# A change to a kernel

A Trainium2 kernel in raw Bass. Each change is traced through the code before it is run; then its result is given, and at the end why.

## The inputs

From the reference program:

~~~python
D_MODEL = 1024
BATCH = 1
SEQ = 512
DEPTH = 1
N_MIXERS = 2
POOL_EXPAND = 2
D_POOL = POOL_EXPAND * D_MODEL
POOL_WINDOWS = (2, 4, 8, 16)
N_POOL_GROUPS = len(POOL_WINDOWS)
POOL_GROUP = D_POOL // N_POOL_GROUPS
HEAD_DIM = 64
N_HEADS = D_MODEL // HEAD_DIM
N_KV = 4
HPG = N_HEADS // N_KV
D_ATT = N_HEADS * HEAD_DIM
D_KV = N_KV * HEAD_DIM
N_BRANCH = 3
CMP_BLOCK = 32
CMP_STRIDE = 16
CMP_HIDDEN = 4 * HEAD_DIM
SEL_BLOCK = 64
SEL_TOPN = 8
WINDOW = 256
Q_BLOCK = 64
NSA_SPLITS = (D_ATT, D_KV, D_KV, D_KV, D_KV, D_KV, D_KV, D_ATT, N_BRANCH * N_HEADS)
NSA_VALUE_SLOTS = (2, 4, 6)
D_NSA_IN = sum(NSA_SPLITS)
N_POOL_LAYERS = (DEPTH + N_MIXERS - 1) // N_MIXERS
N_NSA_LAYERS = DEPTH // N_MIXERS
DN_ALPHA = (2.0 * DEPTH) ** 0.25
DN_BETA = (8.0 * DEPTH) ** -0.25
LN_EPS = 1e-5
NEG_INF = -1e30
FORCE_SCORE = 1e9
CHUNK = 64
MIX_WIDTH = D_MODEL
CONV_W = MIX_WIDTH // 2
LRU_W = MIX_WIDTH - CONV_W
N_CONV_HEADS = 8
N_LRU_HEADS = 8
CONV_HD = CONV_W // N_CONV_HEADS
def setup_inputs(seed=0):
    out = dict(first_inputs(seed))
    for name, value in second_inputs(seed + 1).items():
        if name != "x":
            out[name + "_2"] = value
    return out
def setup_inputs(seed=0):
    import zlib
    import numpy as np
    out = dict(_drawn_inputs(seed))
    spreads = {}
    factors = {'pool_scale': 8.0,
     'norm1_g_2': 5.534,
     'conv_b_b_2': 3.409,
     'b_r_2': 21.672,
     'b_i_2': 8.0,
     'gn_a_2': 52.439,
     'gn_b_2': 59.463,
     'norm2_g_2': 25.721,
     'final_g_2': 25.55}
    for name, (base, spread) in spreads.items():
        noise = np.random.default_rng([zlib.crc32(name.encode()), seed]).standard_normal(out[name].shape)
        drawn = base * np.exp(spread * noise) if base else spread * noise
        out[name] = __import__('jax').numpy.asarray(drawn.astype(out[name].dtype))
    for name, factor in factors.items():
        out[name] = (out[name] * factor).astype(out[name].dtype)
    return out
~~~

## The kernel

This version passes the check below. Parts that the changes do not touch are left out, as marked.

~~~python
import concourse.bass as bass
from concourse import mybir
from contextlib import ExitStack
P = 128
T = 512
NT = T // P
DM = 1024
KD = DM // P
WINDOWS = (2, 4, 8, 16)
NG = len(WINDOWS)
GC = 4
PAD = 16
NKP = NG * GC
ADA_W = 512
ADA_K = KD // 2
PAIRS = (2, 3, 3, 2)
PAIR0 = (0, 2, 5, 8, 10)
NPAIR = 12
ADA_RING = 2
ADA_ACC = 3
W_OUT2_ORDER = (0, 1, 2, 4, 5, 6, 7, 3)
FIRST_LATER = 6
FETCH = 128
DVE_SLOT, ACT_SLOT = 13, 104
WSLOTS = 4
NIN = NG * 8
NWO = 16
NRES = 6
NSEQ = NIN + NWO - NRES
FIRST2 = NIN + NWO
NJ = 4
XR, GR, GCT, XA, GB = range(5)
HEADS = 8
TOPK = 16
NKEYS = 128
DKH = 64
RING = 8
PLACES = (32, 40, 48, 108, 116, 124, 132, 148)
LATER = 4
STEPS = NT * HEADS
SLOTS = HEADS * TOPK
LN_EPS = 1e-5
EPS = 1e-6
ALPHA = 2.0 ** 0.25
LOWEST = -3.0e38
C_C, C_SCALE = 0, 8
C_CONVA, C_CONVB = 24, 36
C_CBB, C_BR, C_BI, C_LAM, C_GNA, C_GNB, NPAR = 52, 56, 60, 64, 68, 72, 76
def mixers_and_peer(nc, x, xT, par, ln_g, ln_b, w_in, w_grp, w_out, w_ada, b_ada, norm1, w_in2,
                    w_r, w_i, w_out2, norm2, w_q, keysT, experts, final_g, out):
    f32, u32, f32r = mybir.dt.float32, mybir.dt.uint32, mybir.dt.float32r
    ALU, ACT, AX = mybir.AluOpType, mybir.ActivationFunctionType, mybir.AxisListType
    with ExitStack() as ctx:
        def sb(name, shape, dt=f32):
            return ctx.enter_context(nc.sbuf_tensor(name, shape, dt))
        def sem(name):
            return ctx.enter_context(nc.semaphore(name))
        XRES = (nc.sbuf_base + 31) // 32 * 32
        xres = sb("xres", [P, NT, DM])
        ada = sb("ada", [P, 6, DM])
        LNW = (nc.sbuf_base + 31) // 32 * 32
        lnw = sb("lnw", [P, 2, DM])
        ident = sb("ident", [P, P])
# ... lines 64 to 68 left out
        stats = sb("stats", [P, 17])
# ... lines 70 to 72 left out
        KB = 256
        ARENA = (nc.sbuf_base + 31) // 32 * 32
        arena = sb("arena", [P, 156 * KB])
        def view(kb, n):
            at = int(kb * KB)
            return arena[:, at:at + n]
        def parts(name, kb, slots, n):
            t = nc.alloc_sbuf_tensor_at(name, [P, slots, 2, n], f32r, offset=ARENA + int(kb * 1024))
            return t
# ... lines 82 to 114 left out
        wq = view(0, KD * DM).rearrange("p (k f) -> p k f", k=KD)
        outb = view(76, DM)
        diag = view(56, RING * P).rearrange("p (r f) -> p r f", r=RING)
        h2 = view(92, NT * DM).rearrange("p (t f) -> p t f", t=NT)
        cur = lnw[:, 1, 0:2 * NKEYS].rearrange("p (c n) -> p c n", c=2)
        cand = lnw[:, 1, 256:512].rearrange("p (a b) -> p a b", a=TOPK)
        gate, dots, acts = (lnw[:, 1, 512 + 32 * i:544 + 32 * i].rearrange("p (e n) -> p e n", e=2) for i in range(3))
        idxf = lnw[:, 1, 608:624]
        keys = view(144, HEADS * NKEYS).rearrange("p (h n) -> p h n", h=HEADS)
        h2T = lnw[:, 0, :].rearrange("p (k f) -> p k f", k=KD)
        qT = ada[:, 0, 0:2 * P].rearrange("p (a t) -> p a t", a=2)
        hot = ada[:, 0, 256:768].rearrange("p (k c a) -> p k c a", k=TOPK, c=2)
        rest = ada[:, 0, 768:1024]
# ... lines 128 to 130 left out
        def slot(n):
            return view(PLACES[n % RING], 2 * DM)
        def hl_of(n):
            if NSEQ <= n < FIRST2:
                i = n - NSEQ
                return wres_hl[:, i, :, :] if i < 4 else wres2_hl[:, i - 4, :, :]
            r = n % WSLOTS
            if r < WSLOTS - 1:
                return w_hl[:, r, :, :]
            return w_hl_lnw[:, :, :] if n < NSEQ else w_hl_top[:, :, :]
        def raw_of(n):
            if NSEQ <= n < FIRST2:
                i = n - NSEQ
                return view((76 + 8 * i if i < 4 else 60 + 8 * (i - 4)) + 4, DM)
            r = n % WSLOTS
            if r < WSLOTS - 1:
                return view(32 + 8 * r + 4, DM)
            return lnw[:, 1, :] if n < NSEQ else view(152, DM)
        def raw_arrival(n):
            if n < NSEQ:
                return raw_arr[n % WSLOTS], 16 * (n // WSLOTS + 1)
            if n < FIRST2:
                return res_arr[n - NSEQ], 16
            return raw2_arr[n % WSLOTS], 16 * ((n - FIRST2) // WSLOTS + 1)
        def mm_count(n):
            return n + 1 if n < NSEQ else n + 1 - NRES
        def ada_bank(p):
            if p >= PAIR0[NG]:
                return ps[6 + p - PAIR0[NG]]
            g = max(g for g in range(NG) if PAIR0[g] <= p)
            return ps[4 + p - PAIR0[g]]
        topv = sb("topv", [P, 2, TOPK])
        topi = sb("topi", [P, 2, TOPK], u32)
        topf = sb("topf", [P, 2, TOPK])
        best = sb("best", [P, TOPK])
        bpos = sb("bpos", [P, TOPK], u32)
        ab = sb("ab", [P, TOPK, 2], u32)
        abf = sb("abf", [P, TOPK, 2])
        iota16 = sb("iota16", [P, TOPK])
        top1 = sb("top1", [P, 1])
        esum = sb("esum", [P, 1])
        tanhs = sb("tanhs", [P, 2, TOPK])
        idx = sb("idx", [P, 2, TOPK], u32)
        ps = [ctx.enter_context(nc.psum_tensor(f"ps{i}", [P, T], f32)) for i in range(8)]
# ... lines 175 to 213 left out
        rn_ready = sem("rn_ready")
        h2n_ready = sem("h2n_ready")
        y2_mm, y2_read, h2_ready, h2_tr, h2T_ready = map(
            sem, ("y2_mm", "y2_read", "h2_ready", "h2_tr", "h2T_ready"))
        q_mm, q_copied, score_mm, score_ready = map(sem, ("q_mm", "q_copied", "score_mm", "score_ready"))
        arr = [sem(f"arr{r}") for r in range(RING)]
        slot_free = sem("slot_free")
        pool_go = sem("pool_go")
        vec_go = sem("vec_go")
        best_ready, half_tanh, idx_ready = map(sem, ("best_ready", "half_tanh", "idx_ready"))
        dots_done, gelu_done, diag_ready = map(sem, ("dots_done", "gelu_done", "diag_ready"))
        tile_mm, tile_read = sem("tile_mm"), sem("tile_read")
        out_ready, out_stored, outb_free = sem("out_ready"), sem("out_stored"), sem("outb_free")
        COLUMNS = {None: slice(0, T), 0: slice(0, P), 1: slice(P, T)}
        def root_of(n):
            return rn if n % 2 == 0 else den
        def score_out(h, c):
            return ps[6 + c][:, h % 2 * NKEYS:(h % 2 + 1) * NKEYS]
        block = ctx.enter_context(nc.Block())
        def row_on_all(row):
            return row.rearrange("(a n) -> a n", a=1).to_broadcast([P, DM])
        @block.sync
        def _(sp):
            def load_chunk(n):
                if n < NSEQ:
                    if n >= WSLOTS:
                        sp.wait_ge(w_mm, n - WSLOTS + 1)
                elif n >= FIRST2 + WSLOTS:
                    sp.wait_ge(w_mm, mm_count(n - WSLOTS))
                if n < NIN:
                    src = w_in[n // 8, n % 8, :, :]
                elif n < FIRST2:
                    src = w_out[n - NIN, :, :]
                else:
                    src = w_in2[(n - FIRST2) // 5, (n - FIRST2) % 5, :, :]
                sp.dma_start(raw_of(n), src).then_inc(raw_arrival(n)[0], 16)
            for k in range(0, KD, 2):
                sp.dma_start(xT_s[:, k:k + 2, :], xT[k * P:(k + 2) * P, :].rearrange("(k p) t -> p k t", p=P)).then_inc(xT_in[k // 2], 16)
                if k == 0:
                    load_chunk(0)
                    sp.dma_start(pars[:, :], par).then_inc(par_in, 16)
            for n in range(1, NIN + 6):
                load_chunk(n)
            sp.wait_ge(yin_ready, NKP)
            for n in range(NSEQ, NSEQ + 4):
                load_chunk(n)
            load_chunk(NIN + 6)
            sp.wait_ge(grp_mm, NKP)
            for t in range(NT):
                sp.dma_start(xres[:, t, :], x[t * P:(t + 1) * P, :]).then_inc(x_in, 16)
            for n in range(NIN + 7, NSEQ):
                load_chunk(n)
            sp.wait_ge(ada_acc, 2 * NPAIR)
            for n in range(NSEQ + 4, FIRST2):
                load_chunk(n)
            sp.wait_ge(w_mm, 40)
            sp.dma_start(lnw[:, 0, :], row_on_all(ln_g)).then_inc(ln_in, 16)
            sp.dma_start(lnw[:, 1, :], row_on_all(ln_b)).then_inc(ln_in, 16)
            sp.wait_ge(w_mm, NSEQ)
            for n in range(FIRST2, FIRST2 + WSLOTS - 1):
                load_chunk(n)
            sp.wait_ge(yout_mm, NT)
            load_chunk(FIRST2 + WSLOTS - 1)
            sp.wait_ge(bd_zero, 2)
            for e in range(2):
                r = slice(64 * e, 64 * e + 64)
                sp.dma_start(bdr[r, :, r], w_r[e, :, :, :]).then_inc(bd_in, 16)
                sp.dma_start(bdi[r, :, r], w_i[e, :, :, :]).then_inc(bd_in, 16)
            sp.dma_start(keys.rearrange("p h n -> p (h n)"), keysT).then_inc(keys_in, 16)
            for n in range(FIRST2 + WSLOTS, FIRST2 + 5 * NJ):
                load_chunk(n)
                if n == FIRST2 + 6:
                    sp.wait_ge(h1_tr, NT)
                    sp.dma_start(wout2.rearrange("p k f -> p (k f)"), w_out2).then_inc(wout2_in, 16)
            sp.wait_ge(w_mm, mm_count(FIRST2 + 5 * NJ - 1))
            sp.dma_start(wq.rearrange("p k f -> p (k f)"), w_q).then_inc(wq_in, 16)
            sp.wait_ge(h2_ready, NT)
            sp.dma_start(fing, row_on_all(final_g)).then_inc(fing_in, 16)
            with sp.Fori(0, NT, 1) as t:
                for half in range(2):
                    sp.wait_ge(out_ready, 2 * t + half + 1)
                    c = slice(half * T, (half + 1) * T)
                    sp.dma_start(out[bass.ds(t * P, P), c], outb[:, c]).then_inc(out_stored, 16)
                sp.wait_ge(out_stored, 32 * t + 32)
                sp.sem_inc(outb_free, 1)
        @block.gpsimd
        def _(pool):
            nc.gpsimd.memset(ident[:, :], 0.0).then_inc(consts, 1)
            nc.gpsimd.memset(ones[:, :], 1.0).then_inc(consts, 1)
            nc.gpsimd.iota(iota16[:, :], pattern=[[1, TOPK]], base=0, channel_multiplier=0,
                           allow_small_or_imprecise_dtypes=True).then_inc(consts, 1)
            nc.gpsimd.iota(invcnt[:, :], pattern=[[1, PAD]], base=1, channel_multiplier=0,
                           allow_small_or_imprecise_dtypes=True).then_inc(consts, 1)
            pool.wait_ge(consts, 4)
            nc.gpsimd.affine_select(out=ident[:, :], in_=ident[:, :], compare_op=ALU.not_equal, fill=1.0,
                                    base=0, pattern=[[-1, P]], channel_multiplier=1).then_inc(consts, 1)
            def load_ada(b):
                if b >= ADA_RING:
                    pool.wait_ge(ada_acc, b - ADA_RING + 1)
                pool.dma_start(adaring[:, b % ADA_RING, :, :].rearrange("p k f -> p (k f)"),
                               w_ada[b, :, :]).then_inc(ada_arr[b % ADA_RING], 16)
            def load_grp(g):
                if g:
                    pool.wait_ge(grp_mm, GC * g)
                pool.dma_start(wgrp.rearrange("p c d -> p (c d)"), w_grp[g, :, :]).then_inc(grp_arr, 16)
            pool.wait_ge(x_hi, KD)
            load_ada(0)
            load_ada(1)
            load_grp(0)
            for n in range(6):
                pool.dma_start(ada[:, n, :], row_on_all(b_ada[n * DM:(n + 1) * DM])).then_inc(bada_in, 16)
            pool.dma_start(ntmp, row_on_all(norm1)).then_inc(ntmp_in, 16)
            for b in range(ADA_RING, 2 * NPAIR):
                load_ada(b)
# ... lines 328 to 330 left out
                if b == 2 * PAIR0[2] + 3:
                    pool.wait_ge(ada_added, 4)
                    pool.dma_start(ntmp, row_on_all(norm2)).then_inc(ntmp_in, 16)
            pool.wait_ge(yout_mm, NT)
            nc.gpsimd.memset(bdr, 0.0).then_inc(bd_zero, 1)
            nc.gpsimd.memset(bdi, 0.0).then_inc(bd_zero, 1)
            pool.wait_ge(w_mm, mm_count(FIRST2 + 5 * NJ - 1))
            with pool.Fori(0, STEPS // 2, 1) as i:
                for e in range(2):
                    pool.wait_ge(idx_ready, 2 * i + e + 1)
                    pool.sem_inc(pool_go, 1)
                    for n in range(TOPK):
                        pool.wait_ge(slot_free, 2 * TOPK * i + TOPK * e + n + 1)
                        pool.sem_inc(pool_go, 1)
                        nc.gpsimd.indirect_dma_start(
                            slot(n), None, experts,
                            bass.IndirectOffsetOnAxis(ap=idx[:, e, n:n + 1], axis=0)).then_inc(arr[n % RING], 16)
        @block.tensor
        def _(pe):
            mm = nc.tensor.matmul
            def split_mm(dst, lhs, rhs, first, final):
                mm(dst, lhsT=lhs[0], rhs=rhs[0], start=first, stop=False)
                mm(dst, lhsT=lhs[0], rhs=rhs[1], start=False, stop=False)
                return mm(dst, lhsT=lhs[1], rhs=rhs[0], start=False, stop=final)
            def chunk_mm(dst, w, x_hl, x_ready=None, halves=None):
                for k in range(KD):
                    if x_ready is not None:
                        pe.wait_ge(x_ready, k + 1)
                    if halves is not None and k % (KD // 2) == 0:
                        pe.wait_ge(halves, 2 * NT - 1 + k // (KD // 2))
                    c = slice(k * P, (k + 1) * P)
                    last = split_mm(dst[:, :], (w[:, 0, c], w[:, 1, c]), (x_hl[:, k, 0, :], x_hl[:, k, 1, :]),
                                    k == 0, k == KD - 1)
                last.then_inc(w_mm, 1)
            pe.wait_ge(consts, 5)
            pe.wait_ge(vconsts, 1)
            def sum_ada(p):
                pe.wait_ge(ada_acc, 2 * p + 2)
                mm(ada_bank(p)[:, :], lhsT=ones[:, :], rhs=adaacc[:, p % ADA_ACC, :], start=True,
                   stop=True).then_inc(acc_mm, 1)
            def sum_pairs(g):
                for i in range(PAIRS[g]):
                    pe.wait_ge(z_ready, GC * g + i + 1)
                    sum_ada(PAIR0[g] + i)
# ... lines 375 to 394 left out
            def wout_mm(c, t, first, final):
                bank = ps[4 * (c // 8) + t]
                w = hl_of(NIN + c)
                for i in range(2):
                    k, f = 2 * (c % 8) + i, slice(i * T, (i + 1) * T)
                    tok = slice(t * P, (t + 1) * P)
                    last = split_mm(bank[:, :], (yin_hi[:, k, tok], yin_lo[:, k, tok]), (w[:, 0, f], w[:, 1, f]),
                                    first and i == 0, final and i == 1)
                return last
# ... lines 404 to 419 left out
            def transpose_h1(t):
                pe.wait_ge(h1_ready, t + 1)
                for k in range(KD):
                    bank = ps[t] if k < 4 else ps[4 + t]
                    last = nc.tensor.transpose(bank[:, (k % 4) * P:(k % 4 + 1) * P],
                                               h1tmp[:, t % 2, k * P:(k + 1) * P], ident[:, :])
                last.then_inc(h1_tr, 1)
# ... lines 427 to 436 left out
            def head_means(n):
                pe.wait_ge(sq_ready, n + 1)
                if n >= 2:
                    pe.wait_ge(rn_ready, n - 1)
                if n % 2:
                    pe.wait_ge(sig_ready, n + 1)
                mm(ps[7 - n % 2][:, :], lhsT=headmean[:, :], rhs=(sqb if n % 2 == 0 else sqa)[:, 0:T],
                   start=True, stop=True).then_inc(norm_mm, 1)
            read_by = {XR: xr_copied, GR: gg_ready, GCT: gc_copied, XA: v_ready, GB: ya_ready}
            for j in range(NJ):
                for s in range(5):
# ... lines 448 to 455 left out
                    if s == GR:
# ... lines 457 to 461 left out
                        mm(ps[6][:, :], lhsT=bdi[:, j, :], rhs=cx[:, 0:T], start=True, stop=True).then_inc(gates_mm, 1)
            def wout2_mm(t, half, n):
                bank = ps[(0, 2, 4, 4)[t] + half]
                k = W_OUT2_ORDER[n]
                last = mm(bank[:, :], lhsT=yT[:, t, k, :], rhs=wout2[:, k, half * T:(half + 1) * T],
                          start=n == 0, stop=n == KD - 1)
                if n == KD - 1:
                    last.then_inc(y2_mm, 1)
# ... lines 470 to 489 left out
            def transpose_h2(src, bank):
                for k in range(KD):
                    last = nc.tensor.transpose(ps[bank + k // 4][:, (k % 4) * P:(k % 4 + 1) * P],
                                               src[:, k * P:(k + 1) * P], ident[:, :])
                last.then_inc(h2_tr, 1)
            def query(h, bank):
                for k in range(KD):
                    last = mm(ps[bank][:, 0:P], lhsT=wq[:, k, (h % HEADS) * P:(h % HEADS + 1) * P],
                              rhs=h2T[:, k, :], start=(k == 0), stop=(k == KD - 1))
                last.then_inc(q_mm, 1)
            def score(h):
                for c in range(2):
                    r = slice(DKH * c, DKH * c + DKH)
                    last = mm(score_out(h, c), lhsT=qT[r, h % 2, :], rhs=keys[r, h % HEADS, :],
                              start=True, stop=True)
                last.then_inc(score_mm, 1)
            pe.wait_ge(h2_ready, 1)
            transpose_h2(h2[:, 0, :], 0)
            pe.wait_ge(v_ready, NJ)
            for n in range(2):
                wout2_mm(1, 1, n)
            pe.wait_ge(wq_in, 16)
            pe.wait_ge(keys_in, 16)
            pe.wait_ge(h2T_ready, 2)
            query(0, 0)
            wout2_mm(1, 1, 2)
            pe.wait_ge(q_copied, 1)
            pe.wait_ge(rn_ready, 2 * NJ + 2)
            score(0)
            for n in range(3, 6):
                wout2_mm(1, 1, n)
            pe.wait_ge(yT_ready, 2 * NJ + 2)
            for half in range(2):
                for n in range(6, 8):
                    wout2_mm(1, half, n)
            query(1, 1)
            pe.wait_ge(ya_ready, NJ)
            wout2_mm(2, 0, 0)
            pe.wait_ge(q_copied, 2)
            score(1)
            for half in range(2):
                for n in range(1 - half, 8):
                    wout2_mm(2, half, n)
            pe.wait_ge(y2_read, 2)
            pe.wait_ge(q_copied, 2)
            pe.sem_inc(tile_read, 2)
            def expert_step(t, e, later=False):
                h = e + 2
                for n in range(TOPK):
# ... lines 539 to 546 left out
                    if n == 1:
                        if h == HEADS:
                            pe.wait_ge(h2T_ready, 2 * t + 4)
                        query(h, 2 + h % 2)
                    if n == 5:
                        pe.wait_ge(q_copied, HEADS * t + h + 1)
                        pe.wait_ge(score_ready, 2 * HEADS * t + 2 * (h - 1))
                        score(h)
                    if n == 6 and h == HEADS - 1:
# ... lines 556 to 569 left out
        def _(act):
            def hi_part(n):
                act.wait_ge(*raw_arrival(n))
                nc.scalar.copy(hl_of(n)[:, 0, :], raw_of(n)).then_inc(hi_ready, 1)
# ... lines 574 to 582 left out
            def grp_hi_parts(g, *chunks):
                for c in chunks:
                    act.wait_ge(grp_arr, 16 * g + 16)
                    if g:
                        act.wait_ge(grp_mm, GC * g)
                    nc.scalar.copy(wgrp_hi[:, c, :], wgrp[:, c, :]).then_inc(grp_hi, 1)
                    act.wait_ge(m_ready, GC * g + c + 1)
                    nc.scalar.copy(pooled_hi[:, c, :], pooled[:, c, :]).then_inc(grp_hi, 1)
# ... lines 591 to 613 left out
            def yin_hi_part(c):
                act.wait_ge(yin_ready, c + 1)
                nc.scalar.copy(yin_hi[:, c, :], yin[:, c, :]).then_inc(yin_hi_ready, 1)
# ... lines 617 to 623 left out
            def root_of_squares(row, junk, nth):
                act.wait_ge(row_ready, nth)
                nc.scalar.activation(junk, row, ACT.Square, accum_out=stats[:, 14:15])
                act.drain()
                nc.scalar.activation(stats[:, 14:15], stats[:, 14:15], ACT.Sqrt, scale=1.0 / DM,
                                     bias=stats[:, 15:16]).then_inc(root_ready, 1)
            def h1_hi_part(t):
                act.wait_ge(h1_tr, t + 1)
                for b in range(2):
                    k, tok = slice(4 * b, 4 * b + 4), slice(t * P, (t + 1) * P)
                    nc.scalar.copy(h1T_hl[:, k, 0, tok],
                                   ps[4 * b + t][:, :].rearrange("p (k f) -> p k f", k=4)).then_inc(h1_hi, 1)
# ... lines 636 to 646 left out
            def head_root(n, part=None):
                c = COLUMNS[part]
                act.wait_ge(norm_mm, n + 1)
                if n >= 2:
                    act.wait_ge(yT_ready, n - 1)
                nc.scalar.activation(root_of(n)[:, c], ps[7 - n % 2][:, c], ACT.Sqrt,
                                     bias=stats[:, 15:16]).then_inc(rn_ready, 1)
            def next_hi(i):
                if i + 3 < 5 * NJ:
                    hi_part(FIRST2 + i + 3)
# ... lines 657 to 692 left out
            for part in range(2):
                head_root(2 * NJ - 2, part)
                head_root(2 * NJ - 1, part)
            def copy_h2T(nth, bank):
                act.wait_ge(h2_tr, nth)
                for b in range(2):
                    nc.scalar.copy(h2T[:, 4 * b:4 * b + 4, :],
                                   ps[bank + b][:, :].rearrange("p (k f) -> p k f", k=4)).then_inc(h2T_ready, 1)
            def copy_q(h, bank, nth):
                act.wait_ge(q_mm, nth)
                nc.scalar.copy(qT[:, h % 2, :], ps[bank][:, 0:P]).then_inc(q_copied, 1)
            def copy_score(h):
                act.wait_ge(score_mm, h + 1)
                for c in range(2):
                    nc.scalar.copy(cur[:, c, :], score_out(h, c)).then_inc(score_ready, 1)
            def square_half(row, half, nth):
                act.wait_ge(row_ready, nth)
                c = slice(half * T, (half + 1) * T)
                nc.scalar.activation(junk2[:, c], row[:, c], ACT.Square, accum_out=stats[:, 13 + half:14 + half])
                act.drain()
                if half == 0:
                    nc.scalar.activation(stats[:, 12:13], stats[:, 13:14], ACT.Identity, scale=1.0 / DM,
                                         bias=stats[:, 15:16])
            def root_of_halves():
                act.drain()
                nc.scalar.activation(stats[:, 14:15], stats[:, 14:15], ACT.Sqrt, scale=1.0 / DM,
                                     bias=stats[:, 12:13]).then_inc(root_ready, 1)
            for half in range(2):
                square_half(xres[:, 0, :], half, NT + 1 + half)
            root_of_halves()
            copy_h2T(1, 0)
            copy_q(0, 0, 1)
            copy_score(0)
            copy_q(1, 1, 2)
            act.wait_ge(best_ready, 1)
            nc.scalar.activation(best[:, :], best[:, :], ACT.Tanh, scale=0.5).then_inc(half_tanh, 1)
            act.wait_ge(idx_ready, 1)
            copy_score(1)
            root_of_squares(xres[:, 1, :], junk2, NT + 3)
            def act_step(step, parity, switch=None, row=None, late=None):
                for n in range(TOPK):
                    act.wait_ge(dots_done, step * TOPK + n + 1)
                    nc.scalar.activation(acts[:, parity, n:n + 1], dots[:, parity, n:n + 1], ACT.Gelu).then_inc(gelu_done, 1)
                    if row is not None and n in (1, 2):
                        square_half(outb, n - 1, row)
                    if n == 3:
                        act.wait_ge(best_ready, step + 2)
                        nc.scalar.activation(best[:, :], best[:, :], ACT.Tanh, scale=0.5).then_inc(half_tanh, 1)
                    if n == 4:
                        copy_q(parity, 2 + parity, step + 3)
                    if row is not None and n == 5:
                        root_of_halves()
                    if n == 7:
                        act.wait_ge(score_mm, step + 3)
                        for c in range(2):
                            nc.scalar.copy(cur[:, c, :], score_out(parity, c)).then_inc(score_ready, 1)
                    if n == 10 and switch is not None:
                        copy_h2T(switch + 2, 2)
                    if n == 2 and late is not None:
                        root_of_squares(xres[:, late, :], junk2, NT + 2 + late)
            for e in range(LATER):
                act_step(e, e % 2, late={1: 2, 3: 3}.get(e))
            with act.Fori(0, NT - 1, 1) as t:
                act.wait_ge(h2_tr, t + 1)
                nc.scalar.copy(h2next, h2[:, t + 1, :]).then_inc(h2n_ready, 1)
                for e in range(LATER, LATER + HEADS):
                    act_step(t * HEADS + e, e % 2, t if e == HEADS - 3 else None,
                             t + 2 * NT + 2 if e == HEADS + 1 else None)
            act.wait_ge(h2_tr, NT)
            nc.scalar.copy(h2next, h2[:, NT - 1, :]).then_inc(h2n_ready, 1)
            for e in range(LATER, HEADS):
                act_step((NT - 1) * HEADS + e, e % 2, NT - 1 if e == HEADS - 3 else None)
# ... lines 765 to 769 left out
        def _(dve):
# ... lines 771 to 783 left out
            def lo_part(n):
                dve.wait_ge(hi_ready, n + 1)
                tt(hl_of(n)[:, 1, :], raw_of(n), hl_of(n)[:, 0, :].bitcast(f32), ALU.subtract).then_inc(lo_ready, 1)
# ... lines 787 to 801 left out
            def lam_tail(part):
                if part == 0:
                    dve.wait_ge(lam_exp, 1)
                    ts(lscr[:, 0, :], lscr[:, 0, :], 1.0, None, ALU.add).then_inc(lam_one, 1)
                if part == 1:
                    dve.wait_ge(lam_ln, 1)
                    tt(lscr[:, 0, :], lscr[:, 0, :], lscr[:, 1, :], ALU.add)
                    dve.drain()
                    ts(lrate[:, 0, :], lscr[:, 0, :], -4.0, None, ALU.mult).then_inc(lrate_ready, 1)
                    ts(lrate[:, 1, :], lscr[:, 0, :], -8.0, None, ALU.mult).then_inc(lrate_ready, 1)
# ... lines 812 to 824 left out
            def ada_add(p):
                dve.wait_ge(acc_mm, p + 1)
                q, c = p // 2, slice(p % 2 * ADA_W, (p % 2 + 1) * ADA_W)
                dst = ada[:, q, c]
                dve.wait_ge(bada_in, 96)
                last = tt(dst, ada_bank(p)[:, :], dst, ALU.add)
                if q in (1, 4):
                    dve.wait_ge(ntmp_in, 16 if q == 1 else 32)
                    dve.drain()
                    last = stt(dst, dst, 1.0, ntmp[:, c], ALU.add, ALU.mult)
                last.then_inc(ada_added, 1)
# ... lines 836 to 853 left out
            def yin_lo_part(c):
                dve.wait_ge(yin_hi_ready, c + 1)
                tt(yin_lo[:, c, :], yin[:, c, :], yin_hi[:, c, :].bitcast(f32), ALU.subtract).then_inc(yin_lo_ready, 1)
            def split_grp(g, c):
                for n, (dst, src, hi) in enumerate(((wgrp_lo, wgrp, wgrp_hi), (pooled_lo, pooled, pooled_hi))):
                    dve.wait_ge(grp_hi, 2 * GC * g + 2 * c + n + 1)
                    last = tt(dst[:, c, :], src[:, c, :], hi[:, c, :].bitcast(f32), ALU.subtract)
                last.then_inc(grp_lo, 1)
            def gated(g, d):
                c = GC * g + d
                dve.wait_ge(grp_mm, c + 1)
                dve.wait_ge(z_ready, c + 1)
                stt(yin[:, c, :], ps[d][:, :], pars[:, C_SCALE + c:C_SCALE + c + 1], zs[:, d, :],
                    ALU.mult, ALU.mult).then_inc(yin_ready, 1)
# ... lines 868 to 921 left out
            def first_half(t):
                row = xres[:, t, 0:T]
                stt(row, row, ALPHA, ps[t][:, :], ALU.mult, ALU.add)
                dve.drain()
                nc.vector.bn_stats(lnst[:, t, 0:6], row)
# ... lines 927 to 934 left out
            def inverse_root(col, nth):
                dve.wait_ge(root_ready, nth)
                nc.vector.reciprocal(stats[:, col:col + 1], stats[:, col:col + 1])
                dve.drain()
            def h1_lo_part(t):
                for b in range(2):
                    dve.wait_ge(h1_hi, 2 * t + b + 1)
                    k, tok = slice(4 * b, 4 * b + 4), slice(t * P, (t + 1) * P)
                    tt(h1T_hl[:, k, 1, tok], ps[4 * b + t][:, :].rearrange("p (k f) -> p k f", k=4),
                       h1T_hl[:, k, 0, tok].bitcast(f32), ALU.subtract).then_inc(h1_lo, 1)
            dve.wait_ge(ln_in, 32)
            for t in range(NT):
# ... lines 947 to 956 left out
                inverse_root(13, 2 * t + 1)
                stt(row, row, stats[:, 13:14], lnw[:, 1, :], ALU.mult, ALU.add).then_inc(row_ready, 1)
                dve.drain()
                if t >= 2:
                    dve.wait_ge(h1_tr, t - 1)
                tt(h1, row, ada[:, 1, :], ALU.mult)
                inverse_root(14, 2 * t + 2)
                stt(h1, h1, stats[:, 14:15], ada[:, 0, :], ALU.mult, ALU.add).then_inc(h1_ready, 1)
                if t == 2:
                    h1_lo_part(0)
# ... lines 967 to 972 left out
            def par(col, j):
                return pars[:, col + j:col + j + 1]
            def head_norm(n, part=None):
                j, c = n // 2, COLUMNS[part]
                tiles = slice(c.start // P, c.stop // P)
                y, gn, k = (gg, C_GNB, NJ + j) if n % 2 == 0 else (ya, C_GNA, j)
                dve.wait_ge(rn_ready, n + 1 if part != 1 else n + 3)
                r = root_of(n)[:, c]
                nc.vector.reciprocal(r, r)
                dve.drain()
                stt(yT[:, tiles, k, :], y[:, c].rearrange("p (t f) -> p t f", f=P), par(gn, j),
                    r.rearrange("p (t f) -> p t f", f=P), ALU.mult, ALU.mult).then_inc(yT_ready, 1)
            def next_lo(i):
                if i < 5 * NJ:
                    lo_part(FIRST2 + i)
            def first_h2():
                row, hrow = xres[:, 0, :], h2[:, 0, :]
                for half in range(2):
                    c = slice(half * T, (half + 1) * T)
                    dve.wait_ge(y2_mm, half + 1)
                    last = tt(xtmp[:, c], ps[half][:, :], ada[:, 2, c], ALU.mult)
                    dve.drain()
                    tt(row[:, c], row[:, c], xtmp[:, c], ALU.add).then_inc(row_ready, 1)
                last.then_inc(y2_read, 1)
                dve.drain()
                tt(hrow, row, ada[:, 4, :], ALU.mult)
                inverse_root(14, 2 * NT + 1)
                stt(hrow, hrow, stats[:, 14:15], ada[:, 3, :], ALU.mult, ALU.add).then_inc(h2_ready, 1)
            for j in range(NJ):
                if j:
                    next_lo(5 * j + 2)
                dve.wait_ge(xr_copied, j + 1)
                w = C_CONVB + 4 * j
                c = cx[:, 0:T]
                ts(c, xrp[:, 0:T], pars[:, w:w + 1], par(C_CBB, j), ALU.mult, ALU.add)
                for k in range(1, 4):
                    dve.drain()
# ... lines 1010 to 1018 left out
                u, h, y = iu[:, 0:T], hh[:, 0:T], gg[:, 0:T]
                ts(o, o, 0.0, None, ALU.min).then_inc(om_ready, 1)
                tt(u, u, c, ALU.mult)
                dve.drain()
# ... lines 1023 to 1025 left out
                dve.wait_ge(gc_copied, j + 1)
                tt(vp[:, 2:2 + T], gcs[:, 0:T], ps[XA][:, :], ALU.mult).then_inc(v_ready, 1)
                dve.drain()
                w = C_CONVA + 3 * j
# ... lines 1030 to 1040 left out
                dve.wait_ge(gg_ready, j + 1)
                tt(y, y, h, ALU.mult).then_inc(yb_ready, 1)
                dve.wait_ge(w_mm, NSEQ + 5 * j + GB + 1)
                tt(ca, ca, ps[GB][:, :], ALU.mult).then_inc(ya_ready, 1)
            for part in range(2):
                head_norm(2 * NJ - 2, part)
                head_norm(2 * NJ - 1, part)
            first_h2()
            def h2_piece(t, piece):
# ... lines 1050 to 1056 left out
                if piece == 2:
                    dve.drain()
                    tt(row, row, xtmp, ALU.add).then_inc(row_ready, 1)
                if piece == 3:
                    dve.drain()
                    tt(hrow, row, ada[:, 4, :], ALU.mult)
                if piece == 4:
                    inverse_root(14, 2 * NT + t + 1)
                    stt(hrow, hrow, stats[:, 14:15], ada[:, 3, :], ALU.mult, ALU.add).then_inc(h2_ready, 1)
            cf = cand.rearrange("p a b -> p (a b)")
            def key_piece(c, piece):
                dve.drain()
                if piece == 0:
                    nc.vector.max(topv[:, c, 0:8], cur[:, c, :])
                    dve.drain()
                    nc.vector.max_index(topi[:, c, 0:8], topv[:, c, 0:8], cur[:, c, :])
                if piece == 1:
                    nc.vector.match_replace(rest[:, 0:NKEYS], topv[:, c, 0:8], cur[:, c, :], LOWEST)
                    dve.drain()
                    nc.vector.max(topv[:, c, 8:16], rest[:, 0:NKEYS])
                if piece == 2:
                    nc.vector.max_index(topi[:, c, 8:16], topv[:, c, 8:16], rest[:, 0:NKEYS])
                    dve.drain()
                    ts(topf[:, c, :], topi[:, c, :], float(NKEYS) if c == 0 else 1.0, None, ALU.mult)
            def pair_piece(piece):
                dve.drain()
                if piece == 0:
                    tt(cand, topv[:, 0, :].unsqueeze(2).to_broadcast([P, TOPK, TOPK]),
                       topv[:, 1:2, :].to_broadcast([P, TOPK, TOPK]), ALU.add)
                    dve.drain()
                    nc.vector.max(best[:, 0:8], cf)
                if piece == 1:
                    nc.vector.max_index(bpos[:, 0:8], best[:, 0:8], cf)
                if piece == 2:
                    nc.vector.match_replace(rest, best[:, 0:8], cf, LOWEST)
                    dve.drain()
                    nc.vector.max(best[:, 8:16], rest)
                if piece == 3:
                    nc.vector.max_index(bpos[:, 8:16], best[:, 8:16], rest)
                    nc.vector.tensor_copy(top1[:, :], best[:, 0:1])
                if piece == 4:
                    ts(best[:, :], best[:, :], top1[:, 0:1], None, ALU.subtract).then_inc(best_ready, 1)
                    ts(ab[:, :, 0], bpos[:, :], 4, None, ALU.logical_shift_right)
                    ts(ab[:, :, 1], bpos[:, :], TOPK - 1, None, ALU.bitwise_and)
                    dve.drain()
                    nc.vector.tensor_copy(abf[:, :, :], ab[:, :, :])
            def index_piece(piece, to):
                dve.drain()
                if piece == 0:
                    tt(hot, abf[:, :, :].unsqueeze(3).to_broadcast([P, TOPK, 2, TOPK]),
                       iota16[:, :].unsqueeze(1).unsqueeze(1).to_broadcast([P, TOPK, 2, TOPK]), ALU.is_equal)
                if piece == 1:
                    tt(hot, hot, topf[:, :, :].unsqueeze(1).to_broadcast([P, TOPK, 2, TOPK]), ALU.mult)
                if piece == 2:
                    nc.vector.tensor_reduce(idxf, hot.rearrange("p k c a -> p k (c a)"), AX.X, ALU.add)
                if piece == 3:
                    nc.vector.tensor_copy(idx[:, to, :], idxf).then_inc(idx_ready, 1)
            def gate_piece(piece, to):
                plus, minus = tanhs[:, 0, :], tanhs[:, 1, :]
                if piece == 0:
                    ts(plus, best[:, :], 1.0, None, ALU.add)
                    ts(minus, best[:, :], -1.0, 1.0, ALU.mult, ALU.add)
                    dve.drain()
                    nc.vector.reciprocal(minus, minus)
                if piece == 1:
                    dve.drain()
                    nc.vector.tensor_tensor_reduce(out=plus, in0=plus, in1=minus, scale=1.0, scalar=0.0, op0=ALU.mult,
                                                   op1=ALU.add, accum_out=esum[:, :])
                    dve.drain()
                    nc.vector.reciprocal(esum[:, :], esum[:, :])
                    dve.drain()
                    ts(gate[:, to, :], plus, esum[:, 0:1], None, ALU.mult)
            dve.wait_ge(score_ready, 2)
            for c in range(2):
                for piece in range(3):
                    key_piece(c, piece)
            for piece in range(5):
                pair_piece(piece)
            for piece in range(4):
                index_piece(piece, 0)
            dve.wait_ge(half_tanh, 1)
            gate_piece(0, 0)
            gate_piece(1, 0)
            dve.drain()
            for piece in range(5):
                h2_piece(1, piece)
            dve.wait_ge(score_ready, 4)
            for c in range(2):
                for piece in range(3):
# ... lines 1146 to 1149 left out
            def output(t, piece):
                c = slice(piece % 2 * T, (piece % 2 + 1) * T)
                if piece < 2:
# ... lines 1153 to 1156 left out
                    else:
                        dve.wait_ge(slot_free, (t + 1) * SLOTS + RING)
                    tt(outb[:, c], ps[piece][:, :], ada[:, 5, c], ALU.mult).then_inc(tile_read, 1)
                elif piece < 4:
                    dve.drain()
# ... lines 1162 to 1164 left out
                else:
                    if piece == 4:
                        dve.wait_ge(fing_in, 16)
                        inverse_root(14, t + 3 * NT + 1)
                    stt(outb[:, c], outb[:, c], stats[:, 14:15], fing[:, c], ALU.mult, ALU.mult).then_inc(out_ready, 1)
            beside = {(0, 0): (0, 1), (0, 8): (2, 3), (1, 8): (4, 5)}
            late_h2 = {(0, 1): (2, 0), (0, 4): (2, 1), (0, 10): (2, 2), (1, 0): (2, 3), (1, 8): (2, 4),
# ... lines 1172 to 1225 left out
_OUT = (1, T, DM)
def kernel(**inputs):
# ... lines 1228 to 1231 left out
    def channels(v):
        v = v.reshape(-1, v.shape[-1] // P, P)
        return v.transpose(2, 1, 0).reshape(P, -1)
    def k_major(w):
        return w.reshape(-1, P, w.shape[-1]).transpose(1, 0, 2).reshape(P, -1)
# ... lines 1237 to 1266 left out
    for name, v in arrays.items():
        v = np.ascontiguousarray(v)
        feeds[f"in_{name}"] = v
        args.append(nc.dram_tensor(f"in_{name}", v.shape, mybir.dt.from_np(v.dtype), kind="ExternalInput").ap())
    args.append(nc.dram_tensor("out_x", (T, DM), mybir.dt.float32, kind="ExternalOutput").ap())
# ... lines 1272 to 1275 left out
~~~

## The check

Each version is built for the chip and then run in the instruction-level simulator with its race detector on. The run must end, and the outputs must be finite and agree with the reference within bounds. A version can fail by a data race, a semaphore race, a deadlock, NaN or inf, wrong values, a read of memory that it has not written, or a refusal by the build. The simulator fills memory that was never written with NaN and refuses most reads of bytes that still belong to an earlier tile.

## Change 1, to the kernel above

~~~diff
--- before.py
+++ after.py
@@ -21,7 +21,7 @@
 W_OUT2_ORDER = (0, 1, 2, 4, 5, 6, 7, 3)
 FIRST_LATER = 6
 FETCH = 128
-DVE_SLOT, ACT_SLOT = 13, 104
+DVE_SLOT, ACT_SLOT = 127, 106
 WSLOTS = 4
 NIN = NG * 8
 NWO = 16
@@ -32,6 +32,7 @@
 XR, GR, GCT, XA, GB = range(5)
 HEADS = 8
 TOPK = 16
+EIGHT = 8
 NKEYS = 128
 DKH = 64
 RING = 8
@@ -220,6 +221,7 @@
         slot_free = sem("slot_free")
         pool_go = sem("pool_go")
         vec_go = sem("vec_go")
+        half_tr = sem("half_tr")
         best_ready, half_tanh, idx_ready = map(sem, ("best_ready", "half_tanh", "idx_ready"))
         dots_done, gelu_done, diag_ready = map(sem, ("dots_done", "gelu_done", "diag_ready"))
         tile_mm, tile_read = sem("tile_mm"), sem("tile_read")
@@ -287,7 +289,7 @@
                     sp.dma_start(wout2.rearrange("p k f -> p (k f)"), w_out2).then_inc(wout2_in, 16)
             sp.wait_ge(w_mm, mm_count(FIRST2 + 5 * NJ - 1))
             sp.dma_start(wq.rearrange("p k f -> p (k f)"), w_q).then_inc(wq_in, 16)
-            sp.wait_ge(h2_ready, NT)
+            sp.wait_ge(h2_ready, NT + 1)
             sp.dma_start(fing, row_on_all(final_g)).then_inc(fing_in, 16)
             with sp.Fori(0, NT, 1) as t:
                 for half in range(2):
@@ -337,9 +339,10 @@
             pool.wait_ge(w_mm, mm_count(FIRST2 + 5 * NJ - 1))
             with pool.Fori(0, STEPS // 2, 1) as i:
                 for e in range(2):
-                    pool.wait_ge(idx_ready, 2 * i + e + 1)
-                    pool.sem_inc(pool_go, 1)
                     for n in range(TOPK):
+                        if n % EIGHT == 0:
+                            pool.wait_ge(idx_ready, 4 * i + 2 * e + n // EIGHT + 1)
+                            pool.sem_inc(pool_go, 1)
                         pool.wait_ge(slot_free, 2 * TOPK * i + TOPK * e + n + 1)
                         pool.sem_inc(pool_go, 1)
                         nc.gpsimd.indirect_dma_start(
@@ -503,20 +506,26 @@
                     last = mm(score_out(h, c), lhsT=qT[r, h % 2, :], rhs=keys[r, h % HEADS, :],
                               start=True, stop=True)
                 last.then_inc(score_mm, 1)
-            pe.wait_ge(h2_ready, 1)
-            transpose_h2(h2[:, 0, :], 0)
+            for b in range(2):
+                pe.wait_ge(h2_ready, b + 1)
+                for k in range(4 * b, 4 * b + 4):
+                    last = nc.tensor.transpose(ps[b][:, (k % 4) * P:(k % 4 + 1) * P],
+                                               h2[:, 0, k * P:(k + 1) * P], ident[:, :])
+                last.then_inc(half_tr if b == 0 else h2_tr, 1)
             pe.wait_ge(v_ready, NJ)
-            for n in range(2):
-                wout2_mm(1, 1, n)
+            wout2_mm(1, 1, 0)
             pe.wait_ge(wq_in, 16)
             pe.wait_ge(keys_in, 16)
-            pe.wait_ge(h2T_ready, 2)
-            query(0, 0)
-            wout2_mm(1, 1, 2)
+            for k in range(KD):
+                if k % 4 == 0:
+                    pe.wait_ge(h2T_ready, k // 4 + 1)
+                last = mm(ps[0][:, 0:P], lhsT=wq[:, k, 0:P], rhs=h2T[:, k, :], start=(k == 0), stop=(k == KD - 1))
+            last.then_inc(q_mm, 1)
+            wout2_mm(1, 1, 1)
             pe.wait_ge(q_copied, 1)
             pe.wait_ge(rn_ready, 2 * NJ + 2)
             score(0)
-            for n in range(3, 6):
+            for n in range(2, 6):
                 wout2_mm(1, 1, n)
             pe.wait_ge(yT_ready, 2 * NJ + 2)
             for half in range(2):
@@ -526,6 +535,7 @@
             pe.wait_ge(ya_ready, NJ)
             wout2_mm(2, 0, 0)
             pe.wait_ge(q_copied, 2)
+            pe.wait_ge(score_ready, 2)
             score(1)
             for half in range(2):
                 for n in range(1 - half, 8):
@@ -720,13 +730,15 @@
             for half in range(2):
                 square_half(xres[:, 0, :], half, NT + 1 + half)
             root_of_halves()
-            copy_h2T(1, 0)
+            for b in range(2):
+                act.wait_ge(*((half_tr, 1), (h2_tr, 1))[b])
+                nc.scalar.copy(h2T[:, 4 * b:4 * b + 4, :],
+                               ps[b][:, :].rearrange("p (k f) -> p k f", k=4)).then_inc(h2T_ready, 1)
             copy_q(0, 0, 1)
-            copy_score(0)
             copy_q(1, 1, 2)
             act.wait_ge(best_ready, 1)
             nc.scalar.activation(best[:, :], best[:, :], ACT.Tanh, scale=0.5).then_inc(half_tanh, 1)
-            act.wait_ge(idx_ready, 1)
+            act.wait_ge(idx_ready, 2)
             copy_score(1)
             root_of_squares(xres[:, 1, :], junk2, NT + 3)
             def act_step(step, parity, switch=None, row=None, late=None):
@@ -997,7 +1009,9 @@
                 dve.drain()
                 tt(hrow, row, ada[:, 4, :], ALU.mult)
                 inverse_root(14, 2 * NT + 1)
-                stt(hrow, hrow, stats[:, 14:15], ada[:, 3, :], ALU.mult, ALU.add).then_inc(h2_ready, 1)
+                for half in range(2):
+                    c = slice(half * T, (half + 1) * T)
+                    stt(hrow[:, c], hrow[:, c], stats[:, 14:15], ada[:, 3, c], ALU.mult, ALU.add).then_inc(h2_ready, 1)
             for j in range(NJ):
                 if j:
                     next_lo(5 * j + 2)
@@ -1064,14 +1078,17 @@
                     inverse_root(14, 2 * NT + t + 1)
                     stt(hrow, hrow, stats[:, 14:15], ada[:, 3, :], ALU.mult, ALU.add).then_inc(h2_ready, 1)
             cf = cand.rearrange("p a b -> p (a b)")
-            def key_piece(c, piece):
+            def key_piece(c, piece, score=None):
+                row = cur[:, c, :] if score is None else score[c]
                 dve.drain()
                 if piece == 0:
-                    nc.vector.max(topv[:, c, 0:8], cur[:, c, :])
-                    dve.drain()
-                    nc.vector.max_index(topi[:, c, 0:8], topv[:, c, 0:8], cur[:, c, :])
+                    nc.vector.max(topv[:, c, 0:8], row)
+                    dve.drain()
+                    nc.vector.max_index(topi[:, c, 0:8], topv[:, c, 0:8], row)
                 if piece == 1:
-                    nc.vector.match_replace(rest[:, 0:NKEYS], topv[:, c, 0:8], cur[:, c, :], LOWEST)
+                    replaced = nc.vector.match_replace(rest[:, 0:NKEYS], topv[:, c, 0:8], row, LOWEST)
+                    if score is not None:
+                        replaced.then_inc(score_ready, 1)
                     dve.drain()
                     nc.vector.max(topv[:, c, 8:16], rest[:, 0:NKEYS])
                 if piece == 2:
@@ -1110,7 +1127,22 @@
                 if piece == 2:
                     nc.vector.tensor_reduce(idxf, hot.rearrange("p k c a -> p k (c a)"), AX.X, ALU.add)
                 if piece == 3:
-                    nc.vector.tensor_copy(idx[:, to, :], idxf).then_inc(idx_ready, 1)
+                    nc.vector.tensor_copy(idx[:, to, :], idxf).then_inc(idx_ready, 2)
+            def first_indices(half):
+                r = slice(EIGHT * half, EIGHT * half + EIGHT)
+                ts(ab[:, r, 0], bpos[:, r], 4, None, ALU.logical_shift_right)
+                ts(ab[:, r, 1], bpos[:, r], TOPK - 1, None, ALU.bitwise_and)
+                dve.drain()
+                nc.vector.tensor_copy(abf[:, r, :], ab[:, r, :])
+                dve.drain()
+                tt(hot[:, r], abf[:, r, :].unsqueeze(3).to_broadcast([P, EIGHT, 2, TOPK]),
+                   iota16[:, :].unsqueeze(1).unsqueeze(1).to_broadcast([P, EIGHT, 2, TOPK]), ALU.is_equal)
+                dve.drain()
+                tt(hot[:, r], hot[:, r], topf[:, :, :].unsqueeze(1).to_broadcast([P, EIGHT, 2, TOPK]), ALU.mult)
+                dve.drain()
+                nc.vector.tensor_reduce(idxf[:, r], hot[:, r].rearrange("p k c a -> p k (c a)"), AX.X, ALU.add)
+                dve.drain()
+                nc.vector.tensor_copy(idx[:, 0, r], idxf[:, r]).then_inc(idx_ready, 1)
             def gate_piece(piece, to):
                 plus, minus = tanhs[:, 0, :], tanhs[:, 1, :]
                 if piece == 0:
@@ -1126,14 +1158,19 @@
                     nc.vector.reciprocal(esum[:, :], esum[:, :])
                     dve.drain()
                     ts(gate[:, to, :], plus, esum[:, 0:1], None, ALU.mult)
-            dve.wait_ge(score_ready, 2)
+            dve.wait_ge(score_mm, 1)
             for c in range(2):
                 for piece in range(3):
-                    key_piece(c, piece)
-            for piece in range(5):
-                pair_piece(piece)
-            for piece in range(4):
-                index_piece(piece, 0)
+                    key_piece(c, piece, (score_out(0, 0), score_out(0, 1)))
+            pair_piece(0)
+            pair_piece(1)
+            dve.drain()
+            first_indices(0)
+            pair_piece(2)
+            pair_piece(3)
+            dve.drain()
+            ts(best[:, :], best[:, :], top1[:, 0:1], None, ALU.subtract).then_inc(best_ready, 1)
+            first_indices(1)
             dve.wait_ge(half_tanh, 1)
             gate_piece(0, 0)
             gate_piece(1, 0)
~~~

### Trace

**Step 1. Inventory, in diff order.**
- `DVE_SLOT, ACT_SLOT` go from 13, 104 to 127, 106. Their use is not in the printed lines.
- `EIGHT = 8` and semaphore `half_tr` are added.
- Sync waits `h2_ready` at NT+1 before `fing`.
- Pool waits `idx_ready` twice per step, before n=0 and n=8, with `pool_go` incremented each time.
- PE transposes h2 tile 0 in halves (banks 0, 1; `half_tr`, `h2_tr`). Query 0 is split over `h2T_ready` 1 and 2. `wout2_mm(1,1,n)` is regrouped. `score_ready` 2 is awaited before `score(1)`.
- ACT copies h2T in halves, drops `copy_score(0)`, and waits `idx_ready` 2.
- DVE: `first_h2` increments `h2_ready` twice. `key_piece` may read PSUM and increment `score_ready`. `index_piece` increments by 2. `first_indices` is new, touching ab, abf, hot, idxf, idx. The prologue is reordered.

**Step 2. h2 halves.** Does PE read `h2[:, 0, ...]` too early? For b=0 it reads k=0..3, columns 0..511, after `h2_ready` 1. DVE's first `stt` covers columns 0..511. For b=1, columns 512..1023 follow `h2_ready` 2. The product `tt(hrow, ...)` precedes `inverse_root`, which ends with a drain. Transposes into ps[0] and ps[1] need the DVE reads of ps[0] and ps[1] finished. Both occur before either `stt`, and later DVE operations and drains separate them. Closed.

**Step 3. Count of `h2_ready`.** `first_h2` gives 2 and tiles 1, 2, 3 give one each at piece 4, for 5 = NT+1. Sync's wait matches. Would another consumer now pass one early? ACT's `h2next` copies wait on `h2_tr`, and PE's later transposes have `h2n_ready` available. The body of `expert_step` is partly left out, so any wait there cannot be judged.

**Step 4. h2T and query 0.** ACT waits `half_tr` 1, reads ps[0], and gives `h2T_ready` 1, while PE may be writing ps[1]. Those are different banks, which the Trainium skill's PSUM page permits concurrently. ACT then waits `h2_tr` 1 and reads ps[1]. Query 0 writes ps[0] only after `h2T_ready` 1, when the ps[0] copy is complete. Its k=4 waits for 2. Between them ACT touches only ps[1]. The start flag is on k=0 and the stop flag on k=7, with no other group in ps[0]. The `q_mm` count is still 1.

**Step 5. wout2 order.** Tile 1, half 1 is accumulated in ps[3] as n=0, then 1, then 2..5, then 6, 7. Each n appears once and the start is at n=0. The n=2 product moves after the `rn_ready` wait, so it is later than before, and its operand k=2 is not exposed sooner.

**Step 6. DVE reading scores in PSUM.** `score(0)` writes ps[6][:, 0:128] and ps[7][:, 0:128] and increments `score_mm` on the last matmul. DVE waits `score_mm` 1. The Trainium skill's TensorE page says matmuls complete in program order, so bank 6 is also ready. Is the operand legal? `max`, `max_index` and `match_replace` each take one fp32 tensor from PSUM, while topv is in SBUF. The PSUM page lets VectorE read any dtype and excludes the match pairs from its single PSUM input limit. Outputs topv, topi and rest are in SBUF.

**Step 7. Bank collision.** `score(1)` writes columns 128..255 of the same banks. It now waits `score_ready` 2. The increments sit on `match_replace` for c=0 and c=1. For each c, `max` and `max_index` came earlier in DVE order and piece 2 reads nothing in PSUM. At value 2 all PSUM score reads are over. Meanwhile PE writes banks 3, 2, 1 and 4: `wout2_mm(1,..)` uses 2/3, `query(1,1)` uses 1, `wout2_mm(2,0,0)` uses 4. Nothing writes 6 or 7. ACT's last reads of 6 and 7 are the head roots; `rn_ready` reaches 6 + 4 = 10, and PE waits 2*NJ+2 = 10 before `score(0)`.

**Step 8. `score_ready` from two engines.** DVE gives 1 and 2. ACT's `copy_score(1)` waits `score_mm` 2, which PE can produce only after `score_ready` 2, then gives 3 and 4. So the waits for 2 and 4 each have one possible set of increments. For t=0, e=0, h=2 `expert_step` waits 2*(2-1)=2; later totals are unchanged at two per score. A second question is `cur`: DVE does not read it for score 0, so ACT's first write meets no earlier score reader.

**Step 9. Removal of `copy_score(0)`.** ACT runs `copy_q(1,1,2)` straight after `copy_q(0,0,1)`, writing qT[:,1], while `score(0)` reads qT[:,0]. There is no overlap. PE reaches `query(1,1)` without needing `score_ready`, so ACT gets `q_mm` 2 and then `best_ready` 1. DVE's `best_ready` depends only on `score_mm` 1. `half_tanh` follows ACT. ACT's `idx_ready` 2 comes from `first_indices(1)`, placed before DVE's `half_tanh` wait. No cycle appears.

**Step 10. `first_indices` values.** Half 0: bpos[:, 0:8] comes from `pair_piece(1)`, followed by a drain. `ab` is then written, drained, copied to abf and drained again. hot[:, 0:8] has shape [P,8,2,16], since 512/(16·2)=16, matching the broadcasts. topf is written by key piece 2 for both c, with a drain at `pair_piece(0)`. The reduction gives [P,8] in idxf[:, 0:8], drained, then goes to idx[:, 0, 0:8]. Half 1 does the same with 8:16 after `pair_piece(3)` and a drain.

Does half 0 damage anything that `pair_piece(2)` needs? cand is lnw[1] 256..511 and idxf is 608..623. hot is ada[0] 256..767 and rest 768..1023. best[:, 0:8] is still unsubtracted then. All are disjoint. top1 is copied, drained, then subtracted, and best is not touched by `first_indices(1)` while ACT applies Tanh.

**Step 11. `idx_ready` counts.** Pool for step s waits 2s+1, then 2s+2. Step 0: 1, 2, one per half. Step 1: 3, 4, both met by the increment of 2. Middle step 16 (i=8, e=0): 33, 34. Last step 31 (i=15, e=1): 63, 64. Supply is 2 + 2·32 = 66, above the last wait of 64. Pool reading idx[:,0,0:8] while DVE writes idx[:,0,8:16] touches disjoint bytes. The increment of 2 on a DVE instruction is a plain count; the skill's compute rule names steps of 1, a slight doubt about the builder.

**Step 12. Earlier fetches.** Could slots at 32, 40, ... still hold live data? Pool still waits w_mm for the last chunk and `slot_free` n+1 per fetch. `idx_ready` 1 still follows DVE's whole `first_h2` and, through `score_mm` 1 and `q_copied` 1, ACT's work up to `copy_q(0)`. The lost coverage is ACT's own score copy, PE's n=2 product and DVE's pair pieces 2 and 3. The pair pieces use none of the slots. Where wout2 and yT lie is left out, but PE's products n=3..7 already ran beyond the old `idx_ready`, which was therefore not their protection.

**Step 13. `pool_go`.** It now rises 18 per step instead of 17. No printed line waits on it; it can serve as the instruction that carries the preceding wait. The unseen lines are not guessed at.

**Step 14. Weighing.** Every traced suspicion closes. The riskiest new access is DVE's direct read of banks 6 and 7 near `score(1)`, and it is closed by `pe.wait_ge(score_ready, 2)`. Residual risk lies in unseen consumers of `h2_ready` and `pool_go`, and in the slot constants. The forecast is that the version passes.

Verdict before the run: it passes the check (chance of passing: 84 in 100).

### Result

The version passed the check. It also gave the right result on a Trainium2 chip.

## Why change 1 passed

A near version failed with a data race:

~~~text
PsumBankConflict: PSUM bank conflict (core 0): PE WRITE(ps6) and the earlier DVE READ(ps6) both use PSUM bank 6, partitions 0-31, and nothing orders them: the earlier instruction is DVE instruction #501 and engine PE is only synchronized with DVE instructions through #498.
Prior Instruction I-6659 : DVE MatchReplace out=[dt.float32@ada_set+768:[[6144, 128], [1, 128]]] in=[dt.float32@topv_set:[[32, 128], [1, 8]], dt.float32@ps6_set:[[512, 128], [1, 128]]] imm_value=-3e+38  update:S[score_ready]++1
[cut]
~~~

From that version to this one:

~~~diff
--- before.py
+++ after.py
@@ -536,4 +536,5 @@
             wout2_mm(2, 0, 0)
             pe.wait_ge(q_copied, 2)
+            pe.wait_ge(score_ready, 2)
             score(1)
             for half in range(2):
~~~

Score 0 is no longer copied by ACT. DVE now reads it in place through `key_piece(c, piece, (score_out(0, 0), score_out(0, 1)))`, in banks 6 and 7, columns 0 to 127. `score(1)` writes columns 128 to 255 of the same banks.

In the old kernel ACT ran `copy_score(0)` before `copy_q(1, 1, 2)`. PE's `pe.wait_ge(q_copied, 2)` therefore also covered the end of the score reads. With that copy removed, `q_copied` 2 says nothing about DVE's reads of score 0.

The new `pe.wait_ge(score_ready, 2)` restores the order. The increments sit on `match_replace`, the last PSUM read for each c, and piece 2 reads `rest` and `topv`, not PSUM.

The near version differs by that one line. Its message names a PE write of ps6 against DVE's MatchReplace of ps6, the instruction carrying `S[score_ready]++1`, #501, with PE synchronized only through #498. The PE instruction is not printed; it is likely the c = 0 matmul of `score(1)`. The rule comes from the message and from the skill's PSUM page: order engines by bank and quadrant, since disjoint columns still collide.

The trace in hindsight. The forecast was right. Step 7 decided it, with step 8 showing that `score_ready` 2 can come only from DVE's two increments. Step 9 follows the removed `copy_score(0)` through `qT` and possible cycles, but does not say that this copy had stood behind `q_copied` 2.

A false step. Step 12: "The lost coverage is ACT's own score copy, PE's n=2 product and DVE's pair pieces 2 and 3". The old `idx_ready` 1 also followed `pair_piece(4)` and all four index pieces for entries 8 to 15. Those touch none of the fetch slots, so its conclusion stands.

The pass settles for the checker the doubts on an increment of 2 in step 11 and on `h2_ready` and `pool_go` in steps 3 and 13, which rested on left-out lines. Step 12's conclusion on wout2 and yT was partly a guess.

To carry over. When a PSUM result stops being copied by one engine and is read in place by another, check whether an older wait covered the copy only through that engine's program order. Another engine's next write to the same bank and quadrant must be ordered after the new reader's last PSUM read, even at other columns.
